# A change to a kernel

A Trainium2 kernel in raw Bass. Each change is traced through the code before it is run; then its result is given, and at the end why.

## The inputs

From the reference program:

~~~python
D_MODEL = 1024
BATCH = 1
SEQ = 512
DEPTH = 2
CHUNK = 64
Q_BLOCK = 128
N_MIXERS = 2
N_MLA_LAYERS = (DEPTH + 1) // 2
N_GDN_LAYERS = DEPTH // 2
MLA_HEADS = D_MODEL // 128
MLA_NOPE = 128
MLA_ROPE = 64
MLA_V = 128
MLA_Q_LORA = 3 * D_MODEL // 8
MLA_KV_LORA = D_MODEL // 4
ROPE_THETA = 10000.0
GDN_HEADS = D_MODEL // 128
GDN_DK = 128
GDN_DV = 128
GDN_CONV = 4
D_FF = 4 * D_MODEL
NORM_EPS = 1e-6
MAX_POS_OFFSET = 65536
kernel_name = 'hybrid_mla_gdn_sandwich_adaln'
~~~

The reference program's inputs, by name, type and shape:

~~~text
x: float32 [1, 512, 1024]
c: float32 [1, 1024]
positions: int32 [1, 512]
ada_w: float32 [2, 1024, 6144]
ada_b: float32 [2, 6144]
sandwich_g: float32 [2, 4, 1024]
mla_w_in: float32 [1, 1024, 704]
mla_q_norm_g: float32 [1, 384]
mla_kv_norm_g: float32 [1, 256]
mla_w_uq: float32 [1, 384, 1536]
mla_w_ukv: float32 [1, 256, 2048]
mla_w_o: float32 [1, 1024, 1024]
gdn_w_in: float32 [1, 1024, 4112]
gdn_conv_w: float32 [1, 4, 3072]
gdn_a_log: float32 [1, 8]
gdn_dt_bias: float32 [1, 8]
gdn_out_norm_g: float32 [1, 128]
gdn_w_o: float32 [1, 1024, 1024]
ffn_w1: float32 [2, 1024, 4096]
ffn_w2: float32 [2, 4096, 1024]
~~~

## The kernel

This version passes the check below. Parts that the changes do not touch are left out, as marked.

~~~python
from contextlib import ExitStack
import numpy as np
import concourse.bass as bass
from concourse import mybir
F32 = mybir.dt.float32
F32R = mybir.dt.float32r
I32 = mybir.dt.int32
ALU = mybir.AluOpType
ACT = mybir.ActivationFunctionType
AX = mybir.AxisListType
P = 128
D = 1024
SEQ = 512
KD = D // P
TT = SEQ // P
# ... lines 16 to 22 left out
KQ = Q_LORA // P
KKV = KV_LORA // P
# ... lines 25 to 28 left out
QKV_W = 3 * D
# ... lines 30 to 40 left out
def constants():
# ... lines 42 to 45 left out
    for l in range(LEVELS):
        m = 1 << l
        block = np.arange(P // 2)[None, :] // m
        out[:, C_MASK + l * P // 2:C_MASK + (l + 1) * P // 2] = (j // (2 * m) == block) & (j // m % 2 == 1)
# ... lines 50 to 61 left out
def build(nc, a, out):
# ... lines 63 to 67 left out
    with root:
        sems = {}
        def sem(name):
            if name not in sems:
                sems[name] = root.enter_context(nc.semaphore(name))
            return sems[name]
        def sb(stack, name, shape, dt=F32, side="left"):
            return stack.enter_context(nc.sbuf_tensor(name, shape, dt, side=side))
        bank = [root.enter_context(nc.psum_tensor(f"bank{i}", [P, 512], F32)) for i in range(8)]
        sum_bank, mod_bank = bank[6], bank[7]
# ... lines 78 to 84 left out
        ones = sb(root, "ones", [P, P])
        coef = sb(root, "coef", [P, 2, 6 * KD])
        sq = [sb(root, f"sq{i}", [P, SEQ]) for i in range(2)]
# ... lines 88 to 92 left out
        def load_weights(sp, n, src, g=0):
# ... lines 94 to 96 left out
            for part in src if isinstance(src, list) else [src]:
                k, cols = part.shape[1:]
                dst = w_raw[n % 2][:, 0:size[n]].rearrange("p (k n) -> p k n", k=k)[:, :, at:at + cols]
                sp.dma_start(dst, part).then_inc(w_loaded[n % 2], 16)
# ... lines 101 to 110 left out
        def product(pe, ps, s_hi, s_lo, m_hi, m_lo, first, last):
            pe.matmul(ps, s_lo, m_hi, start=first, stop=False)
            pe.matmul(ps, s_hi, m_lo, start=False, stop=False)
            return pe.matmul(ps, s_hi, m_hi, start=False, stop=last)
# ... lines 115 to 119 left out
        def src_of(n):
# ... lines 121 to 135 left out
            if n < N_GWO:
                kind = (n - N_GDN) // 4
                at = 256 * ((n - N_GDN) % 4) + (D, 0, 2 * D, QKV_W + 2 * HEADS)[kind]
# ... lines 139 to 160 left out
        def load_ada(sp, m, g=0):
# ... lines 162 to 164 left out
            slot = ada_slot(m)
# ... lines 166 to 169 left out
            src = a["ada_w"][layer].rearrange("(k p) n -> p k n", p=P)[
                :, :, bass.ds(256 * (m - 24 * layer) + 2048 * g, 256)]
            sp.dma_start(ada_slots[slot], src).then_inc(ada_loaded[slot], 16)
        def ada_slot(m):
            return m if m < 6 else m % 2
        def ada_direct(pe, m):
            pe.wait_ge(ada_loaded[m], 16)
            for i in range(2):
                for k in range(KD):
                    last = pe.matmul(mod_bank[:, 2 * m + i:2 * m + i + 1], ada_slots[ada_slot(m)][:, k, P * i:P * i + P],
                                     c_act[:, k:k + 1], start=k == 0, stop=k == KD - 1)
            last.then_inc(ada_direct_done, 1)
        def first_multiply(dve, d):
# ... lines 183 to 185 left out
            for k in range(1, KD):
                dve.wait_ge(ada_step, KD * d + k)
                dve.scalar_tensor_tensor(acc, ada_slots[ada_slot(m)][:, k], c_act[:, k:k + 1], acc,
                                         ALU.mult, ALU.add).then_inc(ada_step, 1)
        def first_reduce(pe, d):
            m = ADA_SHARED[d]
            pe.wait_ge(ada_step, KD * (d + 1))
            for i in range(2):
                last = pe.matmul(mod_bank[:, 2 * m + i:2 * m + i + 1], first_acc[d][:, P * i:P * i + P], ones[:, 0:1],
                                 start=True, stop=True)
            last.then_inc(ada_reduced, 1)
        def ada_first_finish(dve):
            dve.wait_ge(ada_reduced, len(ADA_SHARED))
            dve.wait_ge(ada_direct_done, N_DIRECT)
            dve.tensor_tensor(coef[:, 0, 0:2 * ADA_FIRST], mod_bank[:, 0:2 * ADA_FIRST],
                              vec[:, V_ADAB:V_ADAB + 2 * ADA_FIRST], ALU.add).then_inc(ada_done, ADA_FIRST)
        def ada_multiply(dve, m, g=0):
# ... lines 203 to 206 left out
            for k in range(1, KD):
                dve.wait_ge(ada_step, KD * (m - N_DIRECT) + k + KD * 8 * g)
                dve.scalar_tensor_tensor(acc, ada_raw[m % 2][:, k], c_act[:, k:k + 1], acc,
                                         ALU.mult, ALU.add).then_inc(ada_step, 1)
        def ada_reduce(pe, m, g=0):
            pe.wait_ge(ada_step, KD * (m + 1 - N_DIRECT) + KD * 8 * g)
            pe.wait_ge(ada_done, m + 8 * g)
            for i in range(2):
                last = pe.matmul(mod_bank[:, i:i + 1], ada_acc[m % 2][:, P * i:P * i + P], ones[:, 0:1],
                                 start=True, stop=True)
            last.then_inc(ada_reduced, 1)
        def ada_finish(dve, m, g=0):
            dve.wait_ge(ada_reduced, m + 1 - N_DIRECT + 8 * g)
            dve.tensor_tensor(coef[:].rearrange("p l c -> p (l c)")[:, bass.ds(2 * m + 16 * g, 2)], mod_bank[:, 0:2],
                              vec[:, bass.ds(V_ADAB + 2 * m + 16 * g, 2)], ALU.add).then_inc(ada_done, 1)
# ... lines 222 to 225 left out
        def square_tiles(act, src, n, name, b=0):
            for k in range(n):
                if k >= 2:
                    act.wait_ge(sem(name + "_summed"), n * b + k - 1)
                act.activation(sq[k % 2][:], src[:, k], ACT.Square).then_inc(sem(name + "_squared"), 1)
        def sum_tiles(pe, n, name, b=0, ps=None):
            for k in range(n):
                sum_tile(pe, k, n, name, b, ps or sum_bank)
        def sum_tile(pe, k, n, name, b, ps):
            pe.wait_ge(sem(name + "_squared"), n * b + k + 1)
            for t in range(TT):
                last = pe.matmul(ps[:, t:t + 1], sq[k % 2][:, P * t:P * t + P], ones[:, 0:1],
                                 start=k == 0 and t == 0, stop=k == n - 1, skip_group_check=True)
            last.then_inc(sem(name + "_summed"), 1)
        def root_of_mean(act, n, name, scale, b=0, ps=None):
            ps = ps or sum_bank
            act.wait_ge(sem(name + "_summed"), n * (b + 1))
            act.activation(rms_tok[:, 0:TT], ps[:, 0:TT], ACT.Sqrt, bias=bias_t[:, 0:1], scale=scale).then_inc(sem(name + "_root"), 1)
# ... lines 244 to 246 left out
        def spread(pe, name, b=0, ps=None):
            ps = ps or sum_bank
            pe.wait_ge(sem(name + "_inv"), b + 1)
            for t in range(TT):
                last = pe.matmul(ps[:, P * t:P * t + P], rms_tok[:, TT + t:TT + t + 1].to_broadcast([P, P]), ident,
# ... lines 252 to 254 left out
        def scale_h(dve, b, inv_rms, hf, xr, h_hi, h_lo):
            for k in range(KD):
# ... lines 257 to 259 left out
                if k >= 1:
                    rest_h(dve, b, k - 1, hf, h_hi, h_lo)
            rest_h(dve, b, KD - 1, hf, h_hi, h_lo)
        def rest_h(dve, b, k, hf, h_hi, h_lo):
            dve.wait_ge(h_hi_ready, KD * b + k + 1)
            dve.tensor_tensor(h_lo[:, k], hf[k % 2][:], h_hi[:, k].bitcast(F32), ALU.subtract).then_inc(h_lo_ready, 1)
        def modulate_h(act, b, l, s, hf, xr, h_hi):
            fac, shift = section(l, s + 1), section(l, s)
            for k in range(KD):
                act.wait_ge(xr_ready, KD * b + k + 1)
                if k >= 2:
                    act.wait_ge(h_lo_ready, KD * b + k - 1)
                act.activation(hf[k % 2][:], xr[k % 2][:], ACT.Identity, bias=shift[:, k:k + 1],
                               scale=fac[:, k:k + 1]).then_inc(hf_ready, 1)
# ... lines 274 to 321 stand in the diff
            g_fac = section(l, s)
            dve.tensor_tensor(g_fac, g_fac, gain(l, 1 if s == 2 else 3), ALU.mult).then_inc(factors_ready, 1)
            if nxt:
                nl, ns = nxt
                dve.scalar_tensor_tensor(section(nl, ns + 1), section(nl, ns + 1), 1.0,
                                         gain(nl, 0 if ns == 0 else 2), ALU.add, ALU.mult).then_inc(factors_ready, 1)
            dve.wait_ge(factors_ready, 1 + 2 * b + (2 if nxt else 1))
            inverse_of_root(dve, "edge_y", b)
            dve.wait_ge(sem("edge_y_spread"), b + 1)
            for k in range(KD + 1):
                if k < KD:
                    if k >= 2:
                        dve.wait_ge(x_new, KD * b + k - 1)
                    dve.scalar_tensor_tensor(xr[k % 2][:], y[:, k], g_fac[:, k:k + 1], sum_bank[:],
                                             ALU.mult, ALU.mult).then_inc(yr_ready, 1)
                if k:
                    dve.wait_ge(yr_ready, KD * b + k)
                    dve.tensor_tensor(x[:, k - 1], x[:, k - 1], xr[(k - 1) % 2][:], ALU.add).then_inc(x_new, 1)
            dve.wait_ge(x_new, KD * (b + 1))
            if nxt:
# ... lines 342 to 344 left out
                inverse_of_root(dve, "edge_x", b)
                dve.wait_ge(sem("edge_x_spread"), b + 1)
                scale_h(dve, b + 1, mod_bank, hf, xr, h_hi, h_lo)
# ... lines 348 to 370 left out
        hf = [y[:, i] for i in range(2)]
# ... lines 372 to 375 left out
        def rope_dve(dve, ps, dst, base, done):
            t0, t1 = rope_t[0][:], rope_t[1][:]
            for b in range(4):
                lo, hi = 32 * b, 32 * (b ^ 1)
                dve.tensor_copy(t1[lo:lo + 32, :], ps[hi:hi + 32, :]).then_inc(done, 1)
            dve.tensor_tensor(t0, ps, cos_t[:], ALU.mult).then_inc(done, 1)
# ... lines 382 to 384 left out
            dve.tensor_tensor(dst, t0, t1, ALU.add).then_inc(done, 1)
            dve.wait_ge(done, base + 7)
        with nc.Block() as block:
            @block.sync
            def _(sp):
                sp.dma_start(const[:], a["const"]).then_inc(const_in, 16)
                for dst, src in ((v1[0:96, :], a["ada_b"].rearrange("l (k p) -> (l k) p", p=P)),
                                 (v1[96:104, :], a["c"].rearrange("b (k p) -> (b k) p", p=P)),
                                 (v1[104:107, :], a["mla_q_norm_g"].rearrange("b (k p) -> (b k) p", p=P)),
                                 (v1[107:109, :], a["mla_kv_norm_g"].rearrange("b (k p) -> (b k) p", p=P)),
                                 (v1[109:110, :], a["gdn_out_norm_g"]),
                                 (v2, a["sandwich_g"].rearrange("l s (k p) -> (l s k) p", p=P)),
                                 (v3, a["gdn_conv_w"].rearrange("b j (k p) -> (b j k) p", p=P))):
                    sp.dma_start(dst, src).then_inc(vec_in, 16)
                sp.dma_start(x_tok, a["x"][0].rearrange("(t p) d -> p t d", p=P)).then_inc(x_in, 16)
                sp.dma_start(pos_i, a["positions"].to_broadcast([P, SEQ])).then_inc(pos_in, 16)
                for m in range(ADA_FIRST - 1):
                    load_ada(sp, m)
                load_weights(sp, 0, src_of(0))
                load_ada(sp, ADA_FIRST - 1)
                load_weights(sp, 1, src_of(1))
                load_ada(sp, ADA_FIRST)
                load_ada(sp, ADA_FIRST + 1)
                for n in range(N_IN, N_UQ):
                    load_weights(sp, n + 2, src_of(n + 2))
                    load_ada(sp, n + 10)
            @block.gpsimd
            def _(pool):
                pool.memset(ones[:], 1.0).then_inc(ones_set, 1)
            @block.tensor
            def _(pe):
# ... lines 416 to 422 left out
                for k in range(KD + 2):
# ... lines 424 to 429 left out
                    if k >= 2:
                        sum_tile(pe, k - 2, KD, "first_x", 0, sum_bank)
# ... lines 432 to 448 left out
                for n in range(N_IN + 1, N_UQ):
                    pe.wait_ge(w_lo_ready, n + 1)
                    hi, lo = w_views(n, KD)
                    for i in range(2):
# ... lines 453 to 456 left out
                        ps = bank[t % 4 if t < KQ + KKV else 4]
                        for k in range(KD):
                            last = product(pe, ps[:], cols[0][:, k], cols[1][:, k], h_hi[:, k], h_lo[:, k],
                                           k == 0, k == KD - 1)
                        last.then_inc(tile_done, 1)
                        for v in (0, 1) if t == 2 else (t - 1,):
                            if v < KQ:
                                sum_tile(pe, v, KQ, "cq", 0, sum_bank)
                            else:
                                sum_tile(pe, v - KQ, KKV, "ckv", 0, bank[5])
# ... lines 467 to 471 left out
            @block.scalar
            def _(act):
# ... lines 474 to 477 left out
                for k in range(KD):
# ... lines 479 to 483 left out
                    act.activation(sq[k % 2][:], x[:, k], ACT.Square).then_inc(sem("first_x_squared"), 1)
                act.wait_ge(sem("eps_set"), 2)
                root_of_mean(act, KD, "first_x", 1 / D)
# ... lines 487 to 491 left out
                modulate_h(act, 0, 0, 0, hf, xr, h_hi)
                round_weights(act, 1)
                act.wait_ge(sin_done, 2)
                for n in range(N_IN, N_UQ):
                    for t in range(2 * n, min(2 * n + 2, KQ + KKV)):
# ... lines 497 to 499 left out
                        slot = sq[t % 2 if t < KQ else (t - KQ) % 2]
                        act.activation(slot[:], bank[t % 4][:], ACT.Square).then_inc(
# ... lines 502 to 505 left out
                root_of_mean(act, KQ, "cq", 1 / Q_LORA)
                act.wait_ge(sem("cq_inv"), 1)
                root_of_mean(act, KKV, "ckv", 1 / KV_LORA, 0, bank[5])
# ... lines 509 to 511 left out
            @block.vector
            def _(dve):
# ... lines 514 to 527 left out
                step(dve.tensor_scalar(turns, ang, 1 / two_pi, 12582912.0, ALU.mult, ALU.add), 3)
                step(dve.tensor_scalar(turns, turns, -12582912.0, None, ALU.add), 4)
                for n, part in ((5, p1), (6, p2)):
                    step(dve.scalar_tensor_tensor(ang, turns, -part, ang, ALU.mult, ALU.add), n)
                step(dve.scalar_tensor_tensor(ang, turns, -p3, ang, ALU.mult, ALU.add), 7)
                step(dve.tensor_scalar(wrap, ang, np.pi / 2, None, ALU.add), 8)
                for n, r in ((9, ang), (13, wrap)):
                    step(dve.tensor_scalar(turns, r, 1 / two_pi, 12582912.0, ALU.mult, ALU.add), n)
                    step(dve.tensor_scalar(turns, turns, -12582912.0, None, ALU.add), n + 1)
                    step(dve.scalar_tensor_tensor(r, turns, -two_pi, r, ALU.mult, ALU.add), n + 2)
# ... lines 538 to 548 left out
                dve.scalar_tensor_tensor(section(0, 1), section(0, 1), 1.0, gain(0, 0), ALU.add,
                                         ALU.mult).then_inc(factors_ready, 1)
                dve.wait_ge(sem("first_x_spread"), 1)
                scale_h(dve, 0, sum_bank, hf, xr, h_hi, h_lo)
# ... lines 553 to 559 left out
                for name, at, n in (("cq", 0, KQ), ("ckv", KQ, KKV)):
# ... lines 561 to 567 left out
                    for k in range(at, at + n):
                        g = vec[:, V_QN + k:V_QN + k + 1]
                        inv_rms = sum_bank if name == "cq" else bank[5]
# ... lines 571 to 582 left out
        with nc.Block() as block:
# ... lines 584 to 587 left out
            @block.sync
            def _(sp):
                for n in range(N_UQ, N_WO):
                    load_weights(sp, n + 2, src_of(n + 2))
                    if n in ADA_UP:
                        load_ada(sp, ADA_UP[n] + 2)
            @block.tensor
            def _(pe):
                for n in range(N_UQ, N_WO):
# ... lines 597 to 613 left out
                    else:
                        hi, lo = (v.rearrange("p k (h c) -> p k h c", h=4) for v in w_views(n, KKV))
                        for i in range(8):
                            pe.wait_ge(up_copied, copies_before(n, i) - 3)
                            for k in range(KKV):
                                ps = up_bank(n, i)[:]
                                kv = KQ + k
                                if i < 4:
                                    last = product(pe, ps, hi[:, k, i, 0:NOPE], lo[:, k, i, 0:NOPE], low_hi[:, kv],
                                                   low_lo[:, kv], k == 0, k == KKV - 1)
                                else:
                                    tok = slice(P * (i - 4), P * (i - 3))
                                    last = product(pe, ps, low_hi[:, kv, tok], low_lo[:, kv, tok], hi[:, k, :, NOPE:],
# ... lines 627 to 630 left out
            @block.scalar
            def _(act):
                for n in range(N_UQ, N_WO):
                    round_weights(act, n + 1)
                    for i in range(2 if n < N_UKV else 8):
                        act.wait_ge(tile_done, tiles_to[n] + i + 1)
                        if n < N_UKV:
                            dst = q_nope[:, 2 * (n - N_UQ) + i]
                        elif i < 4:
                            dst = k_nope[:, 4 * (n - N_UKV) + i]
                        else:
                            dst = v_tok[:, i - 4, 512 * (n - N_UKV):512 * (n - N_UKV + 1)]
                        act.activation(dst, up_bank(n, i)[:], ACT.Copy).then_inc(up_copied, 1)
            @block.vector
            def _(dve):
                rope_dve(dve, bank[4][:], k_rope[:], 0, krope_step)
                for n in range(N_UQ, N_WO):
                    rest_weights(dve, n + 1)
                    if n in ADA_UP:
                        ada_multiply(dve, ADA_UP[n])
                    if n < N_UKV:
                        dve.wait_ge(tile_done, tiles_to[n] + 3)
                        rope_dve(dve, up_bank(n, 2)[:], q_rope[:, n - N_UQ], 7 * (n - N_UQ), qrope_step)
                    if n in ADA_UP:
                        ada_finish(dve, ADA_UP[n])
# ... lines 656 to 660 left out
        with ExitStack() as st, nc.Block() as block:
# ... lines 662 to 671 left out
            @block.tensor
            def _(pe):
                def scores(i):
# ... lines 675 to 678 left out
                    ps, keys, qs = into[:, 0:P * (b + 1)], slice(0, P * (b + 1)), slice(P * b, P * b + P)
                    r = ROPE * (h % 2)
                    pe.matmul(ps, q_nope[:, h, qs], k_nope[:, h, keys], start=True, stop=False)
                    pe.matmul(ps, q_rope[r:r + ROPE, h // 2, qs], k_rope[r:r + ROPE, keys], start=False, stop=True)
                    pe.matmul(into[:, P * b:P * b + P], const[0:1, C_EARLY:C_EARLY + P],
                              const[0:1, C_LATE:C_LATE + P], start=False, stop=True,
                              skip_group_check=True).then_inc(scores_ready, 1)
# ... lines 686 to 709 left out
            @block.vector
            def _(dve):
# ... lines 712 to 744 left out
            @block.scalar
            def _(act):
                def round_head(h):
                    act.wait_ge(valued, TT * (h + 1))
                    act.activation(o_hi[:, h], bank[4 + h % 2][:], ACT.Copy).then_inc(o_rounded, 1)
                for i in range(N):
                    s, b = stat[i % 4], items[i][1]
                    act.wait_ge(bias_ready, i + 1)
                    if i >= 3:
                        act.wait_ge(turned, i - 2)
                    act.activation(prob[i % 3][:, 0:P * (b + 1)], score_bank[i % 3][:, 0:P * (b + 1)], ACT.Exp,
                                   bias=s[:, 1:2], scale=ATT_SCALE, accum_out=s[:, 2:3]).then_inc(exp_done, 1)
                    if i >= 9 and i % TT == 1:
                        round_head((i - 9) // TT)
                for h in range((N - 10) // TT + 1, HEADS):
                    round_head(h)
# ... lines 761 to 763 left out
        def out_projection_parts(name, n0, s_hi, s_lo, ada_at, edge, s_ready=None):
            copied = sem(name + "_copied")
            def op_sp(sp, start=0):
                for n in range(n0 + start, n0 + 4):
                    load_weights(sp, n + 2, src_of(n + 2))
                    for m in ada_at[n - n0]:
                        if m + 2 < 48:
                            load_ada(sp, m + 2)
            def op_pe(pe):
                for n in range(n0, n0 + 4):
                    pe.wait_ge(w_lo_ready, n + 1)
                    hi, lo = w_views(n, KD)
                    if n == n0 and s_ready:
                        for k in range(KD):
                            pe.wait_ge(s_ready, k + 1)
                            for i in range(2):
                                last = product(pe, bank[i][:], hi[:, k, P * i:P * i + P], lo[:, k, P * i:P * i + P],
# ... lines 781 to 786 stand in the diff
                            pe.wait_ge(copied, t - 3)
                        for k in range(KD):
# ... lines 789 to 800 stand in the diff
                    for i in range(2):
                        t = 2 * (n - n0) + i
                        act.wait_ge(tile_done, tiles_to[n0] + t + 1)
                        square_y(act, edge, t, bank[t % 4][:])
                        act.activation(y[:, t], bank[t % 4][:], ACT.Copy).then_inc(copied, 1)
            def op_dve(dve):
                for n in range(n0, n0 + 4):
                    rest_weights(dve, n + 1)
                    for m in ada_at[n - n0]:
# ... lines 810 to 818 stand in the diff
                    op_sp(sp)
# ... lines 820 to 828 stand in the diff
                @block.vector
                def _(dve):
                    op_dve(dve)
        out_projection("mla_o", N_WO, o_hi, o_lo, ADA_OUT, 0)
        o_stack.close()
        def mlp(name, l, n0, f_hi, f_lo, with_ada):
            edge = 2 * l
# ... lines 836 to 839 left out
            usq = [sb(u_stack, f"{name}_usq{i}", [P, SEQ], side="right") for i in range(2)]
# ... lines 841 to 849 left out
            def has_ada(j, final):
                return with_ada and (j < 4 or not final)
            with nc.Block() as block:
                @block.sync
                def _(sp):
                    def body(g, final):
                        for j in range(8):
                            if not final:
                                jj = (j + 2) % 8
                                load_weights(sp, n0 + j + 2, ffn_src(l, jj, g + (j + 2) // 8), g)
                            elif n0 + 24 + j + 2 < N_END:
                                load_weights(sp, n0 + 24 + j + 2, src_of(n0 + 24 + j + 2))
                            if has_ada(j + 2 if final else j, final):
                                load_ada(sp, ADA_MLP + j + 2, g)
                    groups(sp, body)
                @block.tensor
                def _(pe):
                    edge_pe(pe, edge, True)
                    def body(g, final):
                        for j in range(8):
                            n = n0 + j
                            pe.wait_ge(w_lo_ready, n + 1 + 8 * g)
                            hi, lo = w_views(n, KD)
                            if j == 0:
                                for k in range(KD):
                                    pe.wait_ge(h_lo_ready, KD * (edge + 1) + k + 1)
                                    for i in range(2):
                                        last = product(pe, bank[i][:], hi[:, k, P * i:P * i + P],
                                                       lo[:, k, P * i:P * i + P], f_hi[:, k], f_lo[:, k],
                                                       k == 0, k == KD - 1)
                                        if k == KD - 1:
                                            last.then_inc(tile_done, 1)
                            for i in range(2 if j else 0):
                                t = 2 * j + i
                                if j < 4:
                                    if t >= 4:
                                        pe.wait_ge(relu_done, u0 + t - 3 + 8 * g)
                                    ps, m_hi, m_lo = bank[t % 4][:], f_hi, f_lo
                                else:
                                    pe.wait_ge(y_added, y0 + t - 7 + 8 * g)
                                    ps, m_hi, m_lo = bank[4 + t % 2][:], u_hi, u_lo
                                for k in range(KD):
                                    if t == 8:
                                        pe.wait_ge(u_rest, u0 + k + 1 + 8 * g)
# ... lines 894 to 899 stand in the diff
                                ada_reduce(pe, ADA_MLP + 7, g)
# ... lines 901 to 910 stand in the diff
                    def body(g, final):
                        for j in range(8):
                            for i in range(2 if j < 4 else 0):
                                t = 2 * j + i
                                act.wait_ge(tile_done, t0 + t + 1 + 16 * g)
                                if t >= 2:
                                    act.wait_ge(u_rest, u0 + t - 1 + 8 * g)
                                act.activation(relu[t % 2][:], bank[t % 4][:], ACT.Relu).then_inc(relu_done, 1)
                                act.wait_ge(relu_done, u0 + t + 1 + 8 * g)
                                act.activation(u_hi[:, t], relu[t % 2][:], ACT.Square).then_inc(u_rounded, 1)
                            for t in range(2 * j - 8, 2 * j - 6) if final and j >= 4 else ():
                                act.wait_ge(y_added, y0 + 2 + 24 + t + 1)
                                square_y(act, edge + 1, t, y[:, t])
                            if not final or (j < 7 and n0 + 24 + j + 2 < N_END):
                                round_weights(act, n0 + j + 2, g)
                    groups(act, body)
                @block.vector
                def _(dve):
                    if l:
                        dve.wait_ge(x_back, 16)
                    edge_dve(dve, edge, (l, 2), (l, 3), usq, relu, f_hi, f_lo, n0 + 1)
                    def body(g, final):
                        for j in range(8):
                            if has_ada(j, final):
                                ada_multiply(dve, ADA_MLP + j, g)
                            if j < 4:
                                for i in range(2):
                                    t = 2 * j + i
                                    dve.wait_ge(relu_done, u0 + t + 1 + 8 * g)
                                    dve.tensor_tensor(usq[t % 2][:], relu[t % 2][:], relu[t % 2][:],
# ... lines 941 to 943 left out
                                    dve.tensor_tensor(u_lo[:, t], usq[t % 2][:], u_hi[:, t].bitcast(F32),
                                                      ALU.subtract).then_inc(u_rest, 1)
                                    if j and i == 0 and has_ada(j - 1, final):
                                        ada_finish(dve, ADA_MLP + j - 1, g)
                            else:
                                for i in range(2):
# ... lines 950 to 952 left out
                                    dve.tensor_tensor(y[:, t - 8], y[:, t - 8], bank[4 + t % 2][:],
                                                      ALU.add).then_inc(y_added, 1)
                                    if i == 0 and has_ada(j - 1, final):
                                        ada_finish(dve, ADA_MLP + j - 1, g)
                            if j == 7 and has_ada(7, final):
                                ada_finish(dve, ADA_MLP + 7, g)
                            if not final or (j < 7 and n0 + 24 + j + 2 < N_END):
# ... lines 960 to 965 left out
        GROUP = HEADS // 2
# ... lines 967 to 978 left out
        def gdn(h_hi, h_lo):
# ... lines 980 to 994 left out
            hf, xr = [lt[:, i] for i in range(2)], [lt[:, 2 + i] for i in range(2)]
# ... lines 996 to 1015 left out
            z_done, ks_ready, r_ready, vn_ready, vn_copied = (
                sem("scan_" + v) for v in ("z_done", "ks", "r", "vn", "vn_copied"))
            o_ready, up_ready, state_ready, o_squared, o_kept, o_summed, oz_ready = (
                sem("scan_" + v) for v in ("o", "up", "state", "o_squared", "o_kept", "o_summed", "oz"))
# ... lines 1020 to 1026 stand in the diff
            def group_of(v, g):
                return v[:, :, GROUP * g:GROUP * g + GROUP]
            def conv_dst(T):
                return kt[:, T] if T < FIRST_Q else q[:, T - FIRST_Q] if T < FIRST_V else v_conv[:, T % 2]
            def conv_tap(T, j):
# ... lines 1032 to 1035 left out
            with nc.Block() as block:
                @block.sync
                def _(sp):
                    sp.dma_start(w_ba, rows(a["gdn_w_in"][0], KD)[:, :, QKV_W:QKV_W + 2 * HEADS]).then_inc(gate_in, 16)
                    for i, name in enumerate(("gdn_a_log", "gdn_dt_bias")):
                        sp.dma_start(head_in[:, i], a[name].to_broadcast([P, HEADS])).then_inc(gate_in, 16)
                    for n in (n0, n0 + 1):
                        load_weights(sp, n + 2, src_of(n + 2))
                    sp.wait_ge(x_new, 2 * KD)
                    sp.dma_start(x_kept, x[:].rearrange("p k t -> p (k t)")).then_inc(x_out, 16)
                    for T in range(1, 2 * 16 - 2):
                        h = T + 1 - V_AT
                        if 0 <= h < HEADS - 1:
                            sp.wait_ge(v_scaled, h + 1)
                            sp.dma_start(v_kept[h], v_conv[:, h % 2]).then_inc(v_out[h % 2], 16)
                        if T % 2 and n0 + (T + 3) // 2 < N_GWO:
                            n = n0 + (T + 3) // 2
                            load_weights(sp, n + 2, src_of(n + 2))
                        if T == 25:
                            for h in range(HEADS - 1):
                                sp.wait_ge(w_ready, UNITS * 6 + h // 2 + 1)
                                sp.wait_ge(v_out[h % 2], 16 * (h // 2 + 1))
                                sp.dma_start(vb[:, h], v_kept[h]).then_inc(v_back[h // GROUP], 16)
                    load_weights(sp, N_GWO + 2, src_of(N_GWO + 2))
                    sp.wait_ge(x_out, 16)
                    sp.wait_ge(ks_ready, 6)
                    sp.dma_start(x[:].rearrange("p k t -> p (k t)"), x_kept).then_inc(x_back, 16)
                    op_sp(sp, 1)
                @block.tensor
                def _(pe):
# ... lines 1066 to 1078 left out
                    def sum_of(T):
# ... lines 1080 to 1082 left out
                        for t in range(TT):
                            at = 32 * (T // 8) + HEADS * t + T % 8
                            last = pe.matmul(norm_bank[:, at:at + 1], sq[T % 2][:, P * t:P * t + P], ones[:, 0:1],
# ... lines 1086 to 1209 left out
                    def sum_outputs(t, g):
# ... lines 1211 to 1213 left out
                        for i, h in enumerate(heads_of(g)):
                            at = HEADS * t + h
                            last = pe.matmul(norm_bank[:, at:at + 1], sq[g][:, P * i:P * i + P], ones[:, 0:1],
# ... lines 1217 to 1228 left out
                    for T in range(2, SCAN_AT):
                        if 0 <= T - 3 < FIRST_V:
                            sum_of(T - 3)
                        if T == 6:
                            pe.wait_ge(gate_step, 12)
                            pe.matmul(bank[3][:, 0:32], const[:, C_TRI:C_TRI + P], flat32(g_[:]), start=True, stop=True)
                            pe.matmul(bank[3][:, 32:64], ones[:], flat32(g_[:]), start=True, stop=True).then_inc(gate_pe, 1)
# ... lines 1236 to 1305 left out
                            pe.wait_ge(on_scaled, h - 2)
                        for t in range(TT):
                            last = pe.transpose(bank[4 + h % 3][:, P * t:P * t + P],
                                                o_rms[:, t, h:h + 1].to_broadcast([P, P]), ident)
                        last.then_inc(on_rows, 1)
# ... lines 1311 to 1317 stand in the diff
                    pool.wait_ge(gate_act, 9)
                    for h in range(HEADS):
                        pool.tensor_copy(tiles4(inv[:, h]), over_tiles(ident)).then_inc(inv_set, 1)
                    for h in range(HEADS):
                        d = tiles4(work[:, h % 2])
                        pool.wait_ge(diff, h + 1)
                        pool.affine_select(d, d, pattern=[[0, TT], [1, P]], compare_op=ALU.is_ge, fill=MASKED, base=0,
                                           channel_multiplier=-1).then_inc(masked, 1)
                        pool.wait_ge(gram_exp, 2 * h + 1)
                        pool.wait_ge(gram, 2 * h + 2)
                        pool.tensor_tensor(q[:, h], q[:, h], work[:, 2 + h % 2], ALU.mult).then_inc(q_decayed, 1)
                    pool.wait_ge(gram_out, 2 * HEADS)
                    pool.wait_ge(q_decayed, HEADS)
                    for b in range(2):
                        pool.memset(work[:, 2 * b:2 * b + 2], 0.0).then_inc(work_zero, 1)
                    for l in range(1, 7):
                        for b in range(2):
                            pool.wait_ge(step_ready, UNITS * (l - 1) + 2 + b + 1)
                            w = halves(work[:, 2 * b:2 * b + 2].rearrange("p i c -> p (i c)"), l, 1)
                            pool.memset(w, 0.0).then_inc(work_zero, 1)
                    for h in range(HEADS):
                        pool.wait_ge(z_done, h + 1)
# ... lines 1340 to 1346 stand in the diff
                        act.wait_ge(tile_done, tile0 + T + 1)
                        if T >= FIRST_V + 2:
                            act.wait_ge(v_out[T % 2], 16 * ((T - FIRST_V) // 2))
                        act.activation(conv_dst(T), bank[T % 2][:], ACT.Identity, scale=conv_tap(T, CONV - 1)).then_inc(
                            conv_first, 1)
# ... lines 1352 to 1354 left out
                    def square(T):
# ... lines 1356 to 1358 left out
                        act.activation(sq[T % 2][:], conv_dst(T), ACT.Square).then_inc(head_squared, 1)
# ... lines 1360 to 1379 left out
                    edge_act(act, 1, (1, 0), hf, xr, h_hi, n0 + 1, round_ba)
# ... lines 1381 to 1417 left out
                    def square_outputs(t, g):
# ... lines 1419 to 1421 left out
                        act.activation(sq[g][:], o_bank[g][:], ACT.Square).then_inc(o_squared, 1)
# ... lines 1423 to 1448 left out
                    op_act(act)
                @block.vector
                def _(dve):
# ... lines 1452 to 1457 left out
                    def convolve(T):
                        dve.wait_ge(conv_first, T + 1)
                        dst, ps = conv_dst(T), bank[T % 2]
                        for j in range(1, CONV):
                            if j > 1:
                                dve.wait_ge(conv_step, 3 * T + j - 1)
                            dve.scalar_tensor_tensor(dst[:, j:], ps[:, 0:SEQ - j], conv_tap(T, CONV - 1 - j), dst[:, j:],
                                                     ALU.mult, ALU.add).then_inc(conv_step, 1)
                    def key_squares(g):
                        dve.wait_ge(head_summed, GROUP * (g + 1))
                        ps = norm_bank[:, 0:32].rearrange("p (t h) -> p t h", h=HEADS)
                        dve.tensor_scalar(group_of(key_sq, g), group_of(ps, g), EPS, None, ALU.add).then_inc(norm_dve, 1)
                    def key_scales(g):
                        dve.wait_ge(norm_act, 2 * g + 2)
                        dve.wait_ge(gate_act, 9)
                        dve.scalar_tensor_tensor(group_of(g_key, g), group_of(key_ln, g), 0.5, group_of(g_cum, g),
                                                 ALU.mult, ALU.add).then_inc(norm_dve, 1)
# ... lines 1475 to 1514 left out
                    def add_steps(l, u):
                        dve.wait_ge(step_ready, UNITS * l + u + 1)
                        if l < 6:
                            part = halves(inv[:, 2 * u:2 * u + 2].rearrange("p i c -> p (i c)"), l, 0)
                            dve.tensor_tensor(part, part, packed(step_bank[:], l), ALU.add)
                        part = halves(inv_t[:, 2 * u:2 * u + 2].rearrange("p i c -> p (i c)"), l, 1)
                        dve.tensor_tensor(part, part, packed(step_t_bank[:], l), ALU.add).then_inc(stepped, 1)
                    edge_dve(dve, 1, (0, 5), (1, 0), hf, xr, h_hi, h_lo, n0 + 1, rest_ba)
                    for T in range(FIRST_Z + 1):
# ... lines 1524 to 1526 left out
                        if T == 2:
                            dve.wait_ge(gate_act, 3)
                            bias = head_in[:, 1:2].to_broadcast([P, TT, HEADS])
                            step(dve.tensor_tensor(t_, ba[:, :, HEADS:], bias, ALU.add), 2)
# ... lines 1531 to 1556 left out
                        if T == 3:
                            dve.wait_ge(gate_act, 5)
                            step(dve.tensor_scalar(u_, e_, 1.0, None, ALU.add), 5)
                            step(dve.scalar_tensor_tensor(e_, u_, -1.0, e_, ALU.add, ALU.subtract), 6)
                        if T == 4:
# ... lines 1562 to 1565 left out
                            step(dve.tensor_tensor(t_, t_, ln_, ALU.add), 10)
# ... lines 1567 to 1576 left out
                        if T == 18:
                            dve.wait_ge(head_summed, FIRST_V)
                            dve.tensor_scalar(flat32(q_eps[:]), norm_bank[:, 32:64], P * EPS, P * EPS * EPS, ALU.mult,
                                              ALU.add).then_inc(norm_dve, 1)
# ... lines 1581 to 1583 left out
                    def residual(t, g):
# ... lines 1585 to 1587 left out
                        for i, h in enumerate(heads_of(g)):
                            last = dve.scalar_tensor_tensor(work[:, g, P * i:P * i + P], ks_bank[:, P * i:P * i + P],
                                                            e_g[:, t, h:h + 1], vb[:, h, P * t:P * t + P], ALU.mult, ALU.add)
                        last.then_inc(r_ready, 1)
                    def next_state(t, g):
# ... lines 1593 to 1597 left out
                        for i, h in enumerate(heads_of(g)):
                            last = dve.scalar_tensor_tensor(state[:, h], state[:, h], e_end[:, t, h:h + 1],
                                                            up_bank_[:, P * i:P * i + P], ALU.mult, ALU.add)
# ... lines 1601 to 1610 left out
                    for g in range(2):
                        dve.wait_ge(o_squared, 6 + g + 1)
                        dve.wait_ge(z_done, HEADS)
                        part = (slice(None), slice(GROUP * g, GROUP * g + GROUP), slice(P * (TT - 1), SEQ))
                        dve.scalar_tensor_tensor(vb[part], tiles4(o_bank[g][:]), vec[:, V_ON:V_ON + 1], z[part],
                                                 ALU.mult, ALU.mult).then_inc(o_kept, 1)
                    dve.wait_ge(o_summed, 2 * TT)
                    dve.scalar_tensor_tensor(flat32(o_rms[:]), norm_bank[:, 0:32], 1 / P, flat32(q_eps[:]), ALU.mult,
                                             ALU.add).then_inc(on_mean, 1)
# ... lines 1620 to 1633 left out
                    op_dve(dve)
# ... lines 1635 to 1648 left out
        with ExitStack() as st, nc.Block() as block:
            xr = [sb(st, f"xr{i}_last", [P, SEQ]) for i in range(2)]
            o_tok = sb(st, "o_tok", [P, TT, D])
            back, back_copied, stored = sem("back"), sem("back_copied"), sem("stored")
            out_bank = [bank[0], bank[1], bank[2], bank[3], bank[4], bank[5], bank[7], bank[0]]
            @block.tensor
            def _(pe):
                edge_pe(pe, 3, False)
                for k in range(KD):
                    pe.wait_ge(x_new, KD * 3 + k + 1)
                    for t in range(TT):
                        i = TT * (k // 4) + t
                        if i == 7 and k == 4:
                            pe.wait_ge(back_copied, 1)
                        last = pe.transpose(out_bank[i][:, P * (k % 4):P * (k % 4) + P], x[:, k, P * t:P * t + P], ident)
                        if k % 4 == 3:
                            last.then_inc(back, 1)
            @block.scalar
            def _(act):
                edge_act(act, 3, False, None, None, None)
                for i in range(2 * TT):
                    act.wait_ge(back, i + 1)
                    act.activation(o_tok[:, i % TT, 512 * (i // TT):512 * (i // TT) + 512], out_bank[i][:],
                                   ACT.Copy).then_inc(back_copied, 1)
            @block.vector
            def _(dve):
                edge_dve(dve, 3, (1, 5), False, None, xr, None, None)
            @block.sync
            def _(sp):
                for i in range(2 * TT):
                    t, cols = i % TT, slice(512 * (i // TT), 512 * (i // TT) + 512)
                    sp.wait_ge(back_copied, i + 1)
                    sp.dma_start(out[0, P * t:P * t + P, cols], o_tok[:, t, cols]).then_inc(stored, 16)
                sp.wait_ge(stored, 16 * 2 * TT)
# ... lines 1683 to 1685 left out
def make(nc, inputs):
# ... lines 1687 to 1691 left out
    out = nc.dram_tensor("out_x", (1, SEQ, D), F32, kind="ExternalOutput").ap()
# ... lines 1693 to 1701 left out
~~~

## The check

Each version is built for the chip and then run in the instruction-level simulator with its race detector on. The run must end, and the outputs must be finite and agree with the reference within bounds. A version can fail by a data race, a semaphore race, a deadlock, NaN or inf, wrong values, a read of memory that it has not written, or a refusal by the build. The simulator fills memory that was never written with NaN and refuses most reads of bytes that still belong to an earlier tile. The race detector takes semaphore waits and drains, with what follows from them, as order. Queue order serves between TensorE's matmuls and transposes, except in the row-tile case below; on another engine it does not order a compute instruction's write after an earlier compute instruction's read, whatever the distance. It also counts as data races, when nothing orders them, two engines on one PSUM bank and 32-partition quadrant, reads included; two matmuls from different row tiles of one tiling mode into one bank and quadrant; and two Pool instructions in which different Q7 cores both read or both write the same 16 partitions, the cores being counted from each operand's start partition. A wait on an engine's compute instruction covers its earlier compute instructions. Most reads of SBUF or PSUM bytes last written under another tensor's name are refused, padding included.

## Change 1, to the kernel above

~~~diff
--- before.py
+++ after.py
@@ -274,48 +274,28 @@
                 act.wait_ge(hf_ready, KD * b + k + 1)
                 act.activation(h_hi[:, k], hf[k % 2][:], ACT.Copy).then_inc(h_hi_ready, 1)
         yr_ready, x_new, factors_ready = sem("yr_ready"), sem("x_new"), sem("factors_ready")
-        ADDS = KD - 2
         def square_y(act, b, t, src):
             if t >= 2:
-                act.wait_ge(sem("edge_y_added"), ADDS * b + t - 1)
-            act.activation(sq[min(t, 1)][:], src, ACT.Square).then_inc(sem("edge_y_squared"), 1)
-        def add_squares(pool, name, b, slots):
-            for k in range(1, KD - 1):
-                pool.wait_ge(sem(name + "_squared"), KD * b + k + 1)
-                if k >= 2:
-                    pool.wait_ge(sem(name + "_added"), ADDS * b + k - 1)
-                pool.tensor_tensor(sq[0][:], sq[0][:], slots[(k - 1) % len(slots)][:], ALU.add).then_inc(sem(name + "_added"), 1)
-        def sum_added(pe, name, b, ps):
-            for part in range(2):
-                if part == 0:
-                    pe.wait_ge(sem(name + "_added"), ADDS * (b + 1))
-                else:
-                    pe.wait_ge(sem(name + "_squared"), KD * (b + 1))
-                for t in range(TT):
-                    last = pe.matmul(ps[:, t:t + 1], sq[part][:, P * t:P * t + P], ones[:, 0:1],
-                                     start=part == 0 and t == 0, stop=part == 1, skip_group_check=True)
-            last.then_inc(sem(name + "_summed"), 1)
+                act.wait_ge(sem("edge_y_summed"), KD * b + t - 1)
+            act.activation(sq[t % 2][:], src, ACT.Square).then_inc(sem("edge_y_squared"), 1)
         def edge_pe(pe, b, nxt):
-            sum_added(pe, "edge_y", b, sum_bank)
+            sum_tile(pe, KD - 1, KD, "edge_y", b, sum_bank)
             spread(pe, "edge_y", b)
             if nxt:
-                sum_added(pe, "edge_x", b, mod_bank)
+                sum_tiles(pe, KD, "edge_x", b, mod_bank)
                 spread(pe, "edge_x", b, mod_bank)
-        def edge_pool(pool, b, hf):
-            add_squares(pool, "edge_x", b, (sq[1], hf[0]))
         def edge_act(act, b, nxt, hf, xr, h_hi, n_round=None, beside=None):
-            root_of_mean(act, 1, "edge_y", 1 / D, b)
+            root_of_mean(act, KD, "edge_y", 1 / D, b)
             if nxt:
                 round_weights(act, n_round)
                 if beside:
                     beside()
                 for k in range(KD):
                     act.wait_ge(x_new, KD * b + k + 1)
-                    if k >= 3:
-                        act.wait_ge(sem("edge_x_added"), ADDS * b + k - 2)
-                    slot = sq[0] if k == 0 else (sq[1], hf[0])[(k - 1) % 2]
-                    act.activation(slot[:], x[:, k], ACT.Square).then_inc(sem("edge_x_squared"), 1)
-                root_of_mean(act, 1, "edge_x", 1 / D, b, mod_bank)
+                    if k >= 2:
+                        act.wait_ge(sem("edge_x_summed"), KD * b + k - 1)
+                    act.activation(sq[k % 2][:], x[:, k], ACT.Square).then_inc(sem("edge_x_squared"), 1)
+                root_of_mean(act, KD, "edge_x", 1 / D, b, mod_bank)
                 modulate_h(act, b + 1, *nxt, hf, xr, h_hi)
         def edge_dve(dve, b, gate, nxt, hf, xr, h_hi, h_lo, n_round=None, beside=None):
             l, s = gate
@@ -781,6 +761,7 @@
                                                s_hi[:, k], s_lo[:, k], k == 0, k == KD - 1)
                                 if k == KD - 1:
                                     last.then_inc(tile_done, 1)
+                        sum_tile(pe, 0, KD, "edge_y", edge, sum_bank)
                     for i in range(0 if n == n0 and s_ready else 2):
                         t = 2 * (n - n0) + i
                         if t >= 4:
@@ -789,12 +770,12 @@
                             last = product(pe, bank[t % 4][:], hi[:, k, P * i:P * i + P], lo[:, k, P * i:P * i + P],
                                            s_hi[:, k], s_lo[:, k], k == 0, k == KD - 1)
                         last.then_inc(tile_done, 1)
+                        if t:
+                            sum_tile(pe, t - 1, KD, "edge_y", edge, sum_bank)
                         for m in ada_at[n - n0 - 1] if i == 0 and n > n0 else ():
                             ada_reduce(pe, m)
                 for m in ada_at[3]:
                     ada_reduce(pe, m)
-            def op_pool(pool):
-                add_squares(pool, "edge_y", edge, (sq[1],))
             def op_act(act):
                 for n in range(n0, n0 + 4):
                     round_weights(act, n + 1)
@@ -810,9 +791,9 @@
                         ada_multiply(dve, m)
                     for m in ada_at[n - n0]:
                         ada_finish(dve, m)
-            return op_sp, op_pe, op_pool, op_act, op_dve
+            return op_sp, op_pe, op_act, op_dve
         def out_projection(name, n0, s_hi, s_lo, ada_at, edge):
-            op_sp, op_pe, op_pool, op_act, op_dve = out_projection_parts(name, n0, s_hi, s_lo, ada_at, edge)
+            op_sp, op_pe, op_act, op_dve = out_projection_parts(name, n0, s_hi, s_lo, ada_at, edge)
             with nc.Block() as block:
                 @block.sync
                 def _(sp):
@@ -820,9 +801,6 @@
                 @block.tensor
                 def _(pe):
                     op_pe(pe)
-                @block.gpsimd
-                def _(pool):
-                    op_pool(pool)
                 @block.scalar
                 def _(act):
                     op_act(act)
@@ -894,6 +872,8 @@
                                     last = product(pe, ps, hi[:, k, P * i:P * i + P], lo[:, k, P * i:P * i + P],
                                                    m_hi[:, k], m_lo[:, k], k == 0, k == KD - 1)
                                 last.then_inc(tile_done, 1)
+                                if final and t > KD:
+                                    sum_tile(pe, t - KD - 1, KD, "edge_y", edge + 1, sum_bank)
                                 if i == 0 and has_ada(j - 1, final):
                                     ada_reduce(pe, ADA_MLP + j - 1, g)
                             if j == 7 and has_ada(7, final):
@@ -901,10 +881,8 @@
                     groups(pe, body)
                 @block.gpsimd
                 def _(pool):
-                    edge_pool(pool, edge, usq)
                     for i in range(2):
                         pool.memset(y[:, 4 * i:4 * i + 4], 0.0).then_inc(y_added, 1)
-                    add_squares(pool, "edge_y", edge + 1, (sq[1],))
                 @block.scalar
                 def _(act):
                     edge_act(act, edge, (l, 3), usq, relu, f_hi, n0 + 1)
@@ -1020,7 +998,7 @@
             on_mean, on_root, on_inv, on_rows, on_scaled, on_hi, on_rest = (
                 sem("on_" + v) for v in ("mean", "root", "inv", "rows", "scaled", "hi", "rest"))
             n0, tile0 = N_GDN, tiles_to[N_GDN]
-            op_sp, op_pe, op_pool, op_act, op_dve = out_projection_parts(
+            op_sp, op_pe, op_act, op_dve = out_projection_parts(
                 "gdn_o", N_GWO, o_hi, o_lo, [[]] * 4, 2, on_rest)
             def flat32(v):
                 return v.rearrange("p t h -> p (t h)")
@@ -1311,7 +1289,6 @@
                     op_pe(pe)
                 @block.gpsimd
                 def _(pool):
-                    edge_pool(pool, 1, hf)
                     for h in range(HEADS):
                         pool.tensor_copy(tiles4(inv_t[:, h]), over_tiles(ident)).then_inc(inv_set, 1)
                     pool.wait_ge(gate_step, 15)
@@ -1340,7 +1317,6 @@
                         pool.wait_ge(o_kept, 4 + h // GROUP + 1)
                         part = slice(0, P * (TT - 1))
                         pool.tensor_tensor(vb[:, h, part], vb[:, h, part], z[:, h, part], ALU.mult).then_inc(oz_ready, 1)
-                    op_pool(pool)
                 @block.scalar
                 def _(act):
                     def first_tap(T):
~~~

### Trace

1. The hunks in order, without judgement.
 - Hunk 1: `add_squares`, `sum_added` and `edge_pool` go. `square_y` now alternates `sq[t % 2]` and waits on `edge_y_summed`. `edge_pe` uses `sum_tile` and `sum_tiles` into `sum_bank` (bank 6) and `mod_bank` (bank 7). `edge_act` alternates `sq[k % 2]`, and `root_of_mean` takes n = KD.
 - Hunks 2 and 3: `op_pe` gains `sum_tile` between products; `op_pool` goes.
 - Hunks 4 and 5: the return tuple shrinks, and `out_projection` loses its Pool body.
 - Hunk 6: the MLP's TensorE body adds `sum_tile` for `final and t > KD`.
 - Hunk 7: the MLP's Pool body keeps only two memsets of `y`.
 - Hunks 8 to 10: the gdn Pool body loses `edge_pool(pool, 1, hf)` and `op_pool(pool)`, and the unpacking is adjusted.

2. Does every tile get summed exactly once? In `mla_o` (`s_ready` None), t = 0 issues nothing, t = 1 issues `sum_tile` 0, t = 4 issues 3, t = 7 issues 6, and `edge_pe` issues 7. In `gdn_o`, the `s_ready` branch issues 0 after its k loop, then t = 2 issues 1 and t = 7 issues 6. In the MLP's final group, t = 9 issues 0, t = 12 issues 3, t = 15 issues 6. Each gives eight increments of `edge_y_summed`. Edges 0, 1, 2 and 3 make the bases 0, 8, 16 and 24, and `root_of_mean` waits for 8 * (b + 1). The counts agree.

3. Can TensorE and ScalarE wait on each other? `sum_tile(t-1)` waits for square t-1, and that needs product t-1, which is already issued. Square t waits for `edge_y_summed` at 8b + t - 1, which is `sum_tile(t-2)`, issued after product t-1. Square 2 needs value 8b + 1, and square 7 needs 8b + 6. In the MLP, j = 5: tile 10 is followed by sum 1, which needs square 1. That needs `y_added` for tile 9, which TensorE finished earlier. ScalarE rounds weight n0 + 7 at j = 5, after squares 2 and 3, and these need tiles 10 and 11 only. No cycle appears among the printed lines.

4. Does accumulation survive being spread over products? The first matmul has `start=k == 0 and t == 0`; columns 1 to 3 find clear bits and overwrite, and later k adds. This is how the Trainium skill's PSUM page describes clear and set bits. The products between use banks 0 to 5, and `ada_reduce` uses bank 7. In gdn, bank 6 holds transposes for h = 2 and 5. The wait `pe.wait_ge(s_ready, k + 1)` up to 8 comes before sum 0; the lines that increment `on_rest` are left out. The head of gdn's TensorE body is left out too, so what precedes its `edge_pe` cannot be read.

5. Are the `sq` slots reused safely? For `edge_x`, k = 0 overwrites `sq[0]`, last read by `edge_y` sum 6, and k = 1 overwrites `sq[1]`, read by sum 7. `root_of_mean` on ScalarE has already waited for 8(b + 1) sums. From k = 2 the wait is 8b + k - 1: k = 2 needs sum 0, k = 7 needs sum 5. The slots are covered, and `edge_x` has edges 0, 1 and 2, so its bases are consecutive as well.

6. Which waits left with the removed Pool blocks? In the MLP the earlier Pool order was `edge_pool(pool, edge, usq)` and then the memsets. That call waited on `edge_x_squared` up to k = 6, value 8b + 7. ScalarE makes that increment only after `x_new` reaches 8b + 7. VectorE makes that `x_new` increment in trip k = 7, after `dve.scalar_tensor_tensor(xr[k % 2][:], y[:, k], g_fac..., sum_bank[:]...)` has been issued for `y[:, 7]`. So the old memsets came after every edge read of `y`.

7. What orders the memsets now? The Pool body in the MLP is complete in the diff: `for i in range(2): pool.memset(y[:, 4 * i:4 * i + 4], 0.0).then_inc(y_added, 1)`. It holds no `wait_ge`. The first memset writes `y[:, 0:4]` and the second `y[:, 4:8]`, as soon as the block begins.

8. Who uses those bytes in the same block? `op_act` wrote them in the preceding block with `act.activation(y[:, t], bank[t % 4][:], ACT.Copy)`. `edge_dve(dve, edge, ...)` reads `y[:, 0]` to `y[:, 7]` after `dve.wait_ge(sem("edge_y_spread"), b + 1)`. That wait follows TensorE's last sum and spread, ScalarE's root and VectorE's inverse. None of these waits on Pool.

9. Could another semaphore close it? The waits before the reads in `edge_dve` are on `factors_ready`, `edge_y_spread` and `x_new`; none counts `y_added`. For the reverse direction Pool would have to wait on VectorE, directly or through another engine's increment, and it waits on nothing. The block boundary comes before both sides. The Trainium skill's architecture overview says engines run in parallel unless a semaphore stands between them. Trip k = 0 reads `y[:, 0]` with the memset of `y[:, 0:4]` unordered; trips 4 to 7 meet the second memset. The suspicion holds.

10. Consequence for values: a memset of zeros at the start of the block is likely to land before the long chain to `edge_y_spread` ends, which would drop the attention branch from `x`. The unordered pair exists on any schedule.

11. The gdn Pool body likewise loses a wait before `pool.tensor_copy(tiles4(inv_t[:, h]), over_tiles(ident))`. Where `inv_t` lies, and what shares its bytes, is left out. Removing `op_pool` at the end takes away only the squares' adder.

12. Forecast: the summation chain, the slots and the counters hold up in the printed lines. The first fault met is in the layer-0 MLP block, where Pool's write of `y` is ordered with none of VectorE's edge reads. A race report is expected ahead of any comparison with the reference.

Verdict before the run: it fails with a data race (chance of passing: 3 in 100).

### Result

The version failed with a data race.

~~~text
RaceCondition: Single-core race (core 0)
READ(y) without proper synchronization with prior op WRITE(y) which is Pool instruction #6, but this READ is only synchronized with Pool instructions through #5.
Prior Instruction I-4394 :  PL Memset out=[dt.float32@y_set:[[4096, 128], [1, 2048]]] mode=Const constant=0  update:S[y_added]++1
Current Instruction I-4745 : DVE TensorScalarPtr wait:S[edge_y_spread]>=1 out=[dt.float32@mlp0_relu0_set:[[512, 128], [1, 512]]] in=[dt.float32@y_set:[[4096, 128], [1, 512]], dt.float32@coef_set+16:[[96, 128], [1, 1]], dt.float32@bank6_set:[[512, 128], [1, 512]]] op0=AluOpType.mult reverse0=False op1=AluOpType.mult reverse1=False apply_transpose=False is_tensor_scalar_addr=False is_scalar_tensor_tensor=True is_tensor_tensor_scan=False negate_second_output=False  update:S[yr_ready]++1
~~~

## Trying a fix

Steps 7 and 9 found this: I-4394's unguarded memset of `y` against I-4745's read, which waits only on `edge_y_spread`. Pool must await `yr_ready` at `KD * (edge + 1)`, counted by those reads. Step 11's gdn copies likely need their lost `edge_x_squared` wait.

~~~diff
--- before.py
+++ after.py
@@ -882,4 +882,5 @@
                 @block.gpsimd
                 def _(pool):
+                    pool.wait_ge(yr_ready, KD * (edge + 1))
                     for i in range(2):
                         pool.memset(y[:, 4 * i:4 * i + 4], 0.0).then_inc(y_added, 1)
@@ -1290,4 +1291,5 @@
                 @block.gpsimd
                 def _(pool):
+                    pool.wait_ge(sem("edge_x_squared"), KD * 2)
                     for h in range(HEADS):
                         pool.tensor_copy(tiles4(inv_t[:, h]), over_tiles(ident)).then_inc(inv_set, 1)
~~~

All eight reads of `y` in an edge increment `yr_ready`, so the totals 8 and 24 put both MLP memsets after them. The gdn wait for 16 squares is reached without Pool in the printed lines, so no cycle is expected. The remaining risk is a left-out gdn line that disturbs the sums in bank 6, or another order that Pool's adders once supplied; this seems small. Chance of passing: 88 in 100.

The patched version passed the check.

The run confirms the MLP wait as a cure, in the simulator only; the patched version was not run on a chip. The gdn wait guesses at left-out lines: no message asked for it, no run tested it alone, and it may be needless order. It asks for 16 squares, where the old Pool body asked for at most 15. In the try, "must" is too strong: any wait that follows the eight reads, such as the old one on `edge_x_squared`, would also order the memsets.

## Why change 1 failed

The deciding rule is the check's: only semaphore waits, drains and what follows from them order two engines. Before the change, `edge_pool(pool, edge, usq)` stood ahead of the memsets and supplied that order through its wait on `edge_x_squared`.

This holds for a chip too: the Trainium skill's architecture overview calls unsynced access to the same memory a real hazard. Early zeros would likely remove the branch held in `y` (not run).

The trace in hindsight. The forecast was right. Steps 6 to 8 decided it, with step 9's finding that Pool waits on nothing.

Step 3, "these need tiles 10 and 11 only", is false: square 3 also waits for `edge_y_summed` at 8b + 2, so for sum 1, issued after tile 10. No cycle follows.

Step 9, "are on `factors_ready`, `edge_y_spread` and `x_new`", is false: `dve.wait_ge(yr_ready, KD * b + k)` also stands before later reads. VectorE raises it, so it orders nothing with Pool.

Step 4 left doubts on left-out lines (`on_rest`, the head of gdn's TensorE body). The patched version keeps those lines, so the check settles them for the simulator only. Step 11's doubt about `inv_t` stays open, because the patched version adds a wait there. Step 10's value effect is a guess, not run.

To carry over. When work is removed from an engine's queue, list the waits that go with it and check whether later writes on that queue, such as a memset of a reused buffer, relied on them to follow another engine's reads or writes.
